# A change to a kernel

A Trainium2 kernel in raw Bass. Each change is traced through the code before it is run; then its result is given, and at the end why.

## The inputs

From the reference program:

~~~python
D_MODEL = 2048
BATCH = 1
SEQ = 512
DEPTH = 1
HEAD_DIM = 64
RWKV_WIDTH = 3 * D_MODEL // 8
POOL_WIDTH = D_MODEL // 4
SB_WIDTH = D_MODEL - RWKV_WIDTH - POOL_WIDTH
D_MIX = RWKV_WIDTH + POOL_WIDTH + SB_WIDTH
RWKV_HEADS = RWKV_WIDTH // HEAD_DIM
SB_HEADS = SB_WIDTH // HEAD_DIM
DECAY_RANK = 64
ICLR_RANK = 64
POOL_WINDOWS = (2, 4, 8, 16)
POOL_GROUPS = len(POOL_WINDOWS)
POOL_GROUP_WIDTH = POOL_WIDTH // POOL_GROUPS
SB_BLOCK = 128
RMS_EPS = 1e-6
GN_EPS = 64e-5
A_COLS = 4 * RWKV_WIDTH + DECAY_RANK + ICLR_RANK
B_COLS = 2 * POOL_WIDTH
C_COLS = 4 * SB_WIDTH
IN_COLS = A_COLS + B_COLS + C_COLS
_first_inputs = first_inputs
_narrow_inputs = first_inputs
DEPTH_2 = 2
CHUNK = 64
N_LEFT_CHUNKS = 8
BAND = (N_LEFT_CHUNKS + 1) * CHUNK
A_HEADS = 16
A_HEAD_DIM = 64
A_WIDTH = A_HEADS * A_HEAD_DIM
MAX_REL = 128
N_REL = 2 * MAX_REL + 1
S5_WIDTH = D_MODEL // 2
S5_GROUP = 16
S5_GROUPS = S5_WIDTH // S5_GROUP
S5_STATE = 64
DT_MIN = 0.001
DT_MAX = 0.1
EPS = 1e-6
def setup_inputs(seed=0):
    out = dict(first_inputs(seed))
    for name, value in second_inputs(seed + 1).items():
        if name != "x":
            out[name + "_2"] = value
    return out
def setup_inputs(seed=0):
    import zlib
    import numpy as np
    out = dict(_drawn_inputs(seed))
    spreads = {}
    factors = {'k_k': 7.946,
     'norm_even_g_2': 8.0,
     'w_in_even_2': 8.0,
     'rel_bias_2': 8.0,
     's5_lambda_re_2': 64.0,
     's5_lambda_im_2': 64.0,
     's5_log_dt_2': 64.0,
     's5_b_re_2': 64.0,
     's5_b_im_2': 64.0,
     's5_c_re_2': 64.0,
     's5_c_im_2': 64.0,
     's5_d_2': 8.0,
     'w_glu_2': 8.0,
     'b_glu_2': 30.462,
     'w_out_even_2': 8.0,
     'norm_odd_g_2': 8.0,
     'w_in_odd_2': 8.0,
     'b_forget_2': 8.0,
     'w_out_odd_2': 8.0}
    for name, (base, spread) in spreads.items():
        noise = np.random.default_rng([zlib.crc32(name.encode()), seed]).standard_normal(out[name].shape)
        drawn = base * np.exp(spread * noise) if base else spread * noise
        out[name] = __import__('jax').numpy.asarray(drawn.astype(out[name].dtype))
    for name, factor in factors.items():
        out[name] = (out[name] * factor).astype(out[name].dtype)
    return out
~~~

## The kernel

This version passes the check below. Parts that the changes do not touch are left out, as marked.

~~~python
from contextlib import ExitStack
import numpy as np
import concourse.bass as bass
from concourse import mybir
F32 = mybir.dt.float32
F32R = mybir.dt.float32r
I32 = mybir.dt.int32
ACT = mybir.ActivationFunctionType
ALU = mybir.AluOpType
AX = mybir.AxisListType
P = 128
T = 512
TB = T // P
D = 2048
KT = D // P
HK = KT // 2
# ... lines 17 to 20 left out
N_SB = N_POOL + 2 * POOL_GROUPS
# ... lines 22 to 24 left out
N_EVEN = N_ZB + 3 * EV_PAIRS
# ... lines 26 to 67 left out
HT = T // 2
# ... lines 69 to 93 left out
def slots(arena, first, count=1):
    return arena[:, first * T:(first + count) * T]
class Order:
    def __init__(self, eng, sem, base=0):
        self.eng, self.sem, self.base, self.turn, self.per, self.k = eng, sem, base, 0, 0, 0
# ... lines 99 to 108 left out
class Steps:
    def __init__(self, sem, names):
        self.sem, self.names = sem, names.split()
        assert len(set(self.names)) == len(self.names)
    def start(self, unit):
        self.unit, self.k = unit, 0
    def mark(self, ins, name):
        assert self.names[self.k] == name, (self.names[self.k], name)
        ins.then_inc(self.sem, 1)
        self.k += 1
    def finish(self):
        assert self.k == len(self.names), self.names[self.k]
    def wait(self, eng, name, unit):
        eng.wait_ge(self.sem, unit * len(self.names) + (self.names.index(name) + 1))
    def wait_before(self, eng, unit):
        if not (isinstance(unit, int) and unit == 0):
            eng.wait_ge(self.sem, unit * len(self.names))
def build_program(nc, stream, x, x_rows, params, consts, near_bias, lora, pool_w, s5_b, s5_c, out):
    with ExitStack() as ctx:
        def sb(name, shape, dt=F32):
# ... lines 129 to 151 stand in the diff
        first_raw = arena[:, 24 * T:28 * T].rearrange("p (h k c) -> p h k c", h=2, k=HK)
        mixed = nc.dram_tensor("mixed", (W7_UNITS, P, T), F32, kind="Internal").ap()
        residual = nc.dram_tensor("residual", (KT, P, T), F32, kind="Internal").ap()
# ... lines 155 to 216 left out
        def load_x(eng, part):
            f0, f1 = X_PARTS[part]
            eng.dma_start(mix[:, f0 * T:f1 * T], x[:, f0:f1, :].rearrange("p a t -> p (a t)")).then_inc(x_loaded[part], 16)
# ... lines 220 to 242 left out
        def gemm(pe, n, par, free=None, act_ready=None, halves=(0, 1), outputs=1, turned=0):
            for h in halves:
# ... lines 245 to 250 left out
                for j in range(HK):
# ... lines 252 to 256 left out
                    first = kt == 0
                    last = kt == (HK - 1 if outputs == 2 else KT - 1)
# ... lines 259 to 301 left out
        PLAIN = 9
# ... lines 303 to 310 left out
        def first_tensor(pe, n, norm):
# ... lines 312 to 317 left out
            for kt in range(PLAIN):
# ... lines 319 to 321 left out
                for tile in (n, n + 1):
                    _, mm = products(2 + tile - n, tile, kt, plain_hi[kt], plain_lo[kt], kt == 0, kt == PLAIN - 1)
# ... lines 324 to 340 left out
        def plain_round(act, norm, ft):
            nc.scalar.activation(plain_hi[ft], mix_tile(ft), ACT.Copy, scale=gain(norm, ft)).then_inc(plain_rounded, 1)
# ... lines 343 to 449 left out
        def tail_vector(dve):
            last = KT - 1
            def half(view, part):
                return view[:, HT * part:HT * part + HT]
            def add(part):
                dve.wait_ge(tail_pe, part + 1)
                nc.vector.tensor_tensor(half(mix_tile(last), part), half(ps[:, tail_bank(part), :], part),
                                        half(res_in[1], part), ALU.add).then_inc(tail_add, 1)
# ... lines 458 to 469 left out
            def scale(tiles, part):
# ... lines 471 to 498 left out
        def out_scalar(act, layer, n0):
# ... lines 500 to 532 left out
            for ft in range(6):
                nc.scalar.activation(slots(arena, ft), mix_tile(ft), ACT.Copy, scale=gain(3, ft)).then_inc(out_gained, 1)
            nc.scalar.activation(norm_st[:, 0, 0:1], eps[:, 1:2], ACT.Sqrt)
            act.wait_ge(norm_acc, KT * layer + KT - 2)
            for part in range(2):
# ... lines 538 to 541 left out
                nc.scalar.activation(norm_st[:, 0, four], ps[:, 7, four], ACT.Sqrt, bias=eps[:, 1:2],
                                     scale=1.0 / D).then_inc(tail_root, 1)
                act.wait_ge(tail_twin, part + 1)
                nc.scalar.activation(out_row[:, cols], tail_twins[part], ACT.Copy).then_inc(tail_copy, 1)
        def mix_round(act, tiles):
            for ft in tiles:
                nc.scalar.activation(act_hi[:, ft, :], mix_tile(ft), ACT.Copy).then_inc(mix_hi, 1)
# ... lines 549 to 558 left out
        def turned_round(act, tiles):
            for ft in tiles:
                nc.scalar.activation(act_hi[:, (ft + HK) % KT, :], mix_tile(ft), ACT.Copy).then_inc(mix_hi, 1)
        def turned_rest(dve, tiles):
            for ft in tiles:
                dve.wait_ge(mix_hi, KT + ft + 1)
                nc.vector.tensor_tensor(act_lo[:, (ft + HK) % KT, :], mix_tile(ft),
                                        act_hi[:, (ft + HK) % KT, :].bitcast(F32), ALU.subtract).then_inc(mix_lo, 1)
        def norm_scalar(act, norm):
            act.wait_ge(norm_mm, norm)
            nc.scalar.activation(norm_st[:, 0, :], ps[:, 7, 0:2 * TB], ACT.Sqrt, bias=eps[:, 1:2],
                                 scale=1.0 / D).then_inc(norm_root, 1)
# ... lines 571 to 579 left out
        def norm_vector(dve, norm):
# ... lines 581 to 591 left out
            def rest(i):
                ft = NORM_ORDER[i]
                dve.wait_ge(norm_hi, KT * norm + i + 1)
                nc.vector.tensor_tensor(act_lo[:, ft, :], norm_in[i % 4] if norm == 1 else mix_tile(ft),
                                        act_hi[:, ft, :].bitcast(F32), ALU.subtract).then_inc(norm_lo, 1)
# ... lines 597 to 608 left out
        def result_gpsimd(pool):
            pool.wait_ge(out_gained, 6)
            for part in range(2):
                pool.wait_ge(tail_copy, part + 1)
                for ft in range(6):
                    half = slots(arena, ft)[:, HT * part:HT * part + HT]
                    nc.gpsimd.tensor_tensor(half, half, out_row[:, HT * part:HT * part + HT],
                                            ALU.mult).then_inc(out_pool, 1)
        def cast(act, m, s, elsewhere=0):
# ... lines 618 to 626 left out
            nc.scalar.activation(w_hi[:, s, :, :], src[:, s % 2, :, :], ACT.Copy).then_inc(cast_done, 1)
# ... lines 628 to 672 left out
        def load_vector(dve):
            def rest(c):
                dve.wait_ge(cast_done, c + 1)
                src = (raw, first_raw)[c % 2]
                nc.vector.tensor_tensor(w_lo[:, RING[c % 4], :, :], src[:, c % 4 // 2, :, :],
                                        w_hi[:, RING[c % 4], :, :].bitcast(F32), ALU.subtract).then_inc(split_done, 1)
            behind = {0: 1, 3: 2, 5: 3, 12: 4, 15: 5}
            rest(0)
            for ft in range(KT):
                dve.wait_ge(x_hi, ft + 1)
                nc.vector.scalar_tensor_tensor(
                    out=act_lo[:, ft, :], in0=mix_tile(ft), scalar=gain(0, ft),
                    in1=act_hi[:, ft, :].bitcast(F32), op0=ALU.mult, op1=ALU.subtract).then_inc(x_lo, 1)
# ... lines 686 to 717 left out
        def load_scalar(act):
# ... lines 719 to 724 left out
            def hi(ft):
# ... lines 726 to 728 left out
                nc.scalar.activation(act_hi[:, ft, :], mix_tile(ft), ACT.Copy, scale=gain(0, ft)).then_inc(x_hi, 1)
# ... lines 730 to 746 left out
            nc.scalar.activation(x_st[:, 1, :], x_st[:, 0, :], ACT.Sqrt, bias=eps[:, 1:2], scale=1.0 / D).then_inc(x_root, 1)
# ... lines 748 to 752 left out
            for ft in range(KT):
# ... lines 754 to 758 left out
                nc.scalar.activation(act_hi[:, ft, :], norm_in[ft % 4], ACT.Copy).then_inc(norm_hi, 1)
# ... lines 760 to 835 left out
        sb_pe = Steps(sem("sb_pe"), "sumq sumk turn z0 z1 tri0 tri1 pv")
        sb_act = Steps(sem("sb_act"), "rootq rootk vn e0 l0 e1 h0 l1 h1 w0 w1 sqq sqk")
# ... lines 838 to 862 left out
        def sb_tensor(pe):
            A, V, S = sb_act, sb_dve, sb_pe
            def unit(u, more):
                n = u * 4 + N_SB
                S.start(u)
                first = Filler(pe, [(n + 2, (N_SB + 2) % 2), (n + 3, (N_SB + 3) % 2)])
# ... lines 869 to 926 left out
        def sb_scalar(act):
# ... lines 928 to 942 left out
            def unit(u, more):
# ... lines 944 to 947 left out
                A.mark(nc.scalar.activation(sb_rt[1], ps[:, 6, :], ACT.Sqrt, bias=eps[:, 1:2],
                                            scale=1.0 / 64), "rootk")
# ... lines 950 to 955 left out
                else:
                    last, par = N_OUT1 - 1, (N_SB + 3) % 2
                    cast(act, last * 2 + 4, (2 * par) % 4)
                    act.wait_ge(pe_half, last * 2 + 1)
                    mix_round(act, range(0, HK))
                    act.wait_ge(pe_half, last * 2 + 2)
# ... lines 962 to 986 left out
                if not more:
                    mix_round(act, range(13, KT - 1))
                    V.wait(act, "mix", u)
# ... lines 990 to 1041 left out
                V.mark(tt(mix_tile(u + 10), ps[:, 2, :], sb_gate, ALU.mult), "mix")
# ... lines 1043 to 1058 left out
        rw_shift = Steps(sem("rw_shift"), " ".join(f"d_{s_} d0_{s_} s_{s_}" for s_ in "rkvg"))
        rw_dve = Steps(sem("rw_dve"), "kk0 cs csp t kn rk kkmax kkrec kkspread qr_r pc kdt kk qr_k b bt bon ln lt0 z0 lt1 lt2 "
# ... lines 1061 to 1063 left out
        rw_up_pe = Steps(sem("rw_up_pe"), "w a")
        rw_up_act = Steps(sem("rw_up_act"), "sg a")
        rw_act = Steps(sem("rw_act"), "kksq p pinv pprev kkroot n_v n_kd n_kq n_b n_lx n_mq u1 u2 u3 u4 mv u5 gh0 gh1 "
                       "yown gs ysq vroot")
        rw_pe = Steps(sem("rw_pe"), "kksum bonus kkall t_v t_kd t_kq t_b ln lx mq u1 x1 z1 u2 x2 z2 u3 x3 z3 "
# ... lines 1069 to 1102 left out
        def over_blocks(view, width, count=BH):
# ... lines 1104 to 1321 left out
        def rwkv_scalar(act):
# ... lines 1323 to 1331 left out
            def unit(u, more):
# ... lines 1333 to 1396 left out
                A.mark(nc.scalar.activation(rw_vroot, ps[:, 7, 0:2 * NB], ACT.Sqrt, bias=eps[:, 2:3],
                                            scale=1.0 / 64), "vroot")
# ... lines 1399 to 1559 left out
                then(tt(mix_tile(u), rw_yc, rw_gate, ALU.mult), "mix")
# ... lines 1561 to 1568 left out
        ODD_SHIFT, ODD_SCALE = 28, float(P) ** -0.5
        MIX_PARTS = ((0, 2), (2, 4), (4, 8), (8, 12), (12, 15))
        at_q_in, at_k_in, at_v_in, at_gate = (slots(arena, j) for j in range(4))
        at_q, at_k, at_v = (slots(arena_r, 4 + j) for j in range(3))
        at_q_lo, at_k_lo, at_v_lo = (slots(arena_r, j) for j in (14, 22, 23))
        AT_PLACE = (0, P, 3 * P, 6 * P)
        at_p = slots(arena, 7, 3)[:, 0:ZW]
        at_pt_lo = slots(arena_r, 7, 3)[:, 0:ZW]
        at_pt = slots(arena_r, 10, 3)[:, 0:ZW]
        at_bias = slots(arena, 18, 8).rearrange("p (h k) -> p h k", k=256)
        FR = ODD_HEADS
        at_cum = slots(arena, 13)
        at_st = sb("at_st", [P, 3, TB])
# ... lines 1582 to 1591 left out
        od_pe = Steps(sem("od_pe"), "s vt tp pv")
        od_act = Steps(sem("od_act"), "vn e0 e1 e2 e3 sc0 sc1 sc2 sc3 pt gs")
        od_dve = Steps(sem("od_dve"), "dc0 dc1 dc2 dc3 diag mx0 mx1 mx2 mx3 vl rec pl mix qh qc kh kc")
        def half_k(view, token_half):
            return view[:, :, HT * token_half:HT * token_half + HT]
        def eight(view, first):
            return slots(view, first, 4).rearrange("p (j t) -> p j t", j=HK)
        mix_k, mix_k_r = (m[:, :].rearrange("p (k t) -> p k t", k=KT) for m in (mix, mix_r))
# ... lines 1600 to 1616 stand in the diff
        fold_pool = Steps(sem("fold_pool"), "l30 l31")
        for steps in (fold_sum, fold_act, fold_dve, fold_pool):
            steps.start(0)
        def four(view, q):
            return view[:, 4 * q:4 * q + 4, :]
        def fold_sums(dve, q, names):
            x11, x21, x22, x12 = (four(s_raw[n], q) for n in "2314")
            F, tt = fold_sum, nc.vector.tensor_tensor
            for name in names:
                if name == "1":
                    F.mark(tt(x22, x21, x22, ALU.add), f"s1{q}")
                elif name == "3":
                    F.wait(dve, f"s1{q}", 0)
                    F.mark(tt(x21, x11, x21, ALU.subtract), f"s3{q}")
                elif name == "2":
                    F.wait(dve, f"s3{q}", 0)
                    F.mark(tt(x11, x22, x11, ALU.subtract), f"s2{q}")
                else:
# ... lines 1635 to 1642 stand in the diff
            for q in range(2):
                fold_act.wait(pool, f"h3{q}", 0)
                fold_pool.mark(nc.gpsimd.tensor_tensor(four(s_lo["3"], q), four(s_raw["3"], q),
                                                       four(s_hi["3"], q).bitcast(F32), ALU.subtract), f"l3{q}")
        def fold_rest(dve, name, q):
# ... lines 1648 to 1650 left out
            fold_dve.mark(nc.vector.tensor_tensor(four(s_lo[name], q), four(s_raw[name], q),
                                                  four(s_hi[name], q).bitcast(F32), ALU.subtract), f"l{name}{q}")
        w7_loaded = {b: sem("w7_loaded" + b) for b in ("11", "21", "12", "22")}
        w7_hi = sem("w7_hi")
# ... lines 1655 to 1661 stand in the diff
        W7_ROLES = ({"11": 0, "21": 1, "12": 2, "22": 3}, {"11": 3, "21": 1, "12": 2, "22": 0})
        W7_SOURCE = ("11", "11", "11", "22", "12", "21", "11")
        W7_POOL = (0, 3, 4, 5, 6)
        W7_CAST = (1, 2, 4, 3, 5, 6, 7)
        OUT3_RAW = [w7_raw[r] for r in (0, 2, 1, 3)]
# ... lines 1667 to 1679 stand in the diff
            return isinstance(u, int) and u == 0 and pp == 0
        def w7_sync(sp):
            def fetch(p, role, pp):
# ... lines 1683 to 1686 left out
            def pair(u, pp):
                p = at_pair(u, pp)
                if not first_pair(u, pp):
# ... lines 1690 to 1692 left out
                if not first_pair(u, pp):
                    sp.wait_ge(w7_lo, p * 5 - 2)
                fetch(p, "12", pp)
                if not first_pair(u, pp):
# ... lines 1697 to 1705 left out
        def out3_sync(sp, load_to):
            last = W7_PAIRS - 1
            w7_prep.wait(sp, "T3", last)
            sp.wait_ge(w7_lo, 5 * last + 2)
            load_to(OUT3_RAW[0], N_OUT3, 0).then_inc(out3_loaded[0], 16)
            sp.wait_ge(mixed_stored, 16 * W7_UNITS)
            for part, product, first in ((0, 1, 26), (1, 1, 28), (2, 2, 18)):
                f0, f1 = MIX_PARTS[part]
                sp.wait_ge(w7_pe, 7 * last + product + 1)
                sp.dma_start(slots(arena, first, f1 - f0).rearrange("p (a t) -> p a t", t=T),
                             mixed[f0:f1, :, :].rearrange("a p t -> p a t")).then_inc(mix_loaded[part], 16)
                if part == 1:
                    sp.wait_ge(w7_lo, 5 * last + 3)
                    load_to(OUT3_RAW[1], N_OUT3, 1).then_inc(out3_loaded[1], 16)
            sp.wait_ge(w7_lo, 5 * last + 5)
            load_to(OUT3_RAW[2], N_OUT3 + 1, 0).then_inc(out3_loaded[2], 16)
# ... lines 1722 to 1728 stand in the diff
            act.wait_ge(w7_pe, 7 * W7_PAIRS - (1, 0, 3, 2)[i])
            nc.scalar.activation(w_hi[:, i, :, :], OUT3_RAW[i], ACT.Copy).then_inc(out3_hi, 1)
        def out3_gpsimd(pool):
            for i in OUT3_ORDER:
# ... lines 1733 to 1735 left out
                for k0 in (0, HK // 2):
                    part = slice(k0, k0 + HK // 2)
                    last = nc.gpsimd.tensor_tensor(w_lo[:, i, part, :], OUT3_RAW[i][:, part, :],
                                                   w_hi[:, i, part, :].bitcast(F32), ALU.subtract)
                last.then_inc(split_done, 2 if i == OUT3_ORDER[-1] else 1)
        def out3_vector(dve):
            dve.wait_ge(out3_hi, 2)
            nc.vector.tensor_tensor(w_lo[:, 2, :, :], OUT3_RAW[2], w_hi[:, 2, :, :].bitcast(F32),
                                    ALU.subtract).then_inc(at_first, 1)
        def out3_round(act, tiles):
            for ft in tiles:
                nc.scalar.activation(act_hi[:, ft, :], slots(arena, 26 + ft if ft < 4 else 14 + ft),
                                     ACT.Copy).then_inc(mix_hi, 1)
        def out3_rest(dve, tiles):
            for ft in tiles:
                dve.wait_ge(mix_hi, KT * 2 + ft + 1)
                nc.vector.tensor_tensor(act_lo[:, ft, :], slots(arena, 26 + ft if ft < 4 else 14 + ft),
                                        act_hi[:, ft, :].bitcast(F32), ALU.subtract).then_inc(mix_early, 1)
        def w7_product(pe, u, par, pp, i):
            p = at_pair(u, pp)
# ... lines 1756 to 1762 left out
            if i == 0:
                if first_pair(u, pp):
                    pe.wait_ge(evac_act, N_ODD + 3 - ODD_SHIFT)
                else:
                    w7_out.wait(pe, "c11", p - 1)
            elif i == 1:
                if first_pair(u, pp):
                    pe.wait_ge(evac_act, N_ODD + 4 - ODD_SHIFT)
                    fold_dve.wait(pe, "l11", 0)
                else:
                    w7_part.wait(pe, "c21", p - 1)
            else:
                if i < 5:
                    w7_part.wait(pe, ("x1", "x5", "x2")[i - 2], p)
                else:
                    w7_out.wait(pe, ("c12", "c22")[i - 5], p)
                if first_pair(u, pp) and i < 4:
# ... lines 1780 to 1792 stand in the diff
            p = at_pair(u, pp)
            if i in (0, 3, 5):
                act.wait_ge(w7_loaded[W7_SOURCE[i]], p * 16 + 16)
            else:
                w7_prep.wait(act, {1: "T1", 2: "T2", 4: "T3", 6: "T4"}[i], p)
            if first_pair(u, pp) and i < W7_RING:
                act.wait_ge(pe_half, 2 * (N_ODD + 2) + i + 1)
            else:
                act.wait_ge(w7_pe, p * 7 + (i - 3))
            nc.scalar.activation(w_hi[:, w7_slot(par, pp, i), :, :], w7_buffer(pp, W7_SOURCE[i]),
                                 ACT.Copy).then_inc(w7_hi, 1)
        def w7_part_out(act, u, pp, name):
            p = at_pair(u, pp)
            b, d = w7_banks(pp)
            scale = 1.0 if pp else ODD_SCALE
            if name == "x1":
                w7_part.start(p)
                act.wait_ge(w7_pe, p * 7 + 1)
                w7_part.mark(nc.scalar.activation(x1, b, ACT.Copy, scale=scale), name)
            elif name == "x5":
                act.wait_ge(w7_pe, p * 7 + 2)
# ... lines 1814 to 1843 stand in the diff
            b11, b21, b12, b22 = (w7_buffer(pp, r) for r in ("11", "21", "12", "22"))
            if name == "T1":
                K.start(p)
# ... lines 1847 to 1849 left out
            elif name == "T2":
# ... lines 1851 to 1853 left out
            elif name == "T3":
                K.mark(tt(b12, b22, b12, ALU.subtract), name)
            elif name == "T4":
# ... lines 1857 to 1860 left out
            else:
# ... lines 1862 to 1864 left out
                K.mark(tt(w_lo[:, slot, :, :], b11, w_hi[:, slot, :, :].bitcast(F32), ALU.subtract), name)
        def w7_gpsimd(pool):
            def unit(u, par):
                for pp in range(2):
                    for i in W7_POOL[first_pair(u, pp):]:
                        slot = w7_slot(par, pp, i)
                        pool.wait_ge(w7_hi, at_pair(u, pp) * 7 + W7_CAST[i])
                        for k0 in (0, HK // 2):
                            part = slice(k0, k0 + HK // 2)
                            last = nc.gpsimd.tensor_tensor(w_lo[:, slot, part, :],
                                                           w7_buffer(pp, W7_SOURCE[i])[:, part, :],
                                                           w_hi[:, slot, part, :].bitcast(F32), ALU.subtract)
                        last.then_inc(w7_lo, 1)
# ... lines 1878 to 1884 left out
        def attention_tensor(pe):
            A, V, S = od_act, od_dve, od_pe
            def turn(u):
# ... lines 1888 to 1895 stand in the diff
            def unit(u, par, more=True):
                S.start(u)
                def fill(pp, *which):
# ... lines 1899 to 1944 left out
        def attention_scalar(act):
# ... lines 1946 to 1957 left out
            def scaled(u):
                V.wait(act, "rec", u)
                for b in range(TB):
                    o, w = AT_PLACE[b], (b + 1) * P
                    A.mark(nc.scalar.activation(at_p[:, o:o + w], at_p[:, o:o + w], ACT.Copy,
                                                scale=at_st[:, 2, b:b + 1]), f"sc{b}")
# ... lines 1964 to 1966 left out
            def unit(u, par, last=False):
# ... lines 1968 to 1980 left out
                out(0, "x5")
# ... lines 1982 to 1985 left out
                out(0, "x2")
# ... lines 1987 to 1991 left out
                out(0, "c21")
                cast(1, 3)
                cast(1, 2)
                out(1, "x1")
                V.wait(act, "mix", u)
                act.dma_start(mixed[bass.ds(u, 1), :, :].rearrange("a p t -> (a p) t"), at_gate).then_inc(mixed_stored, 16)
                cast(1, 4)
                out(1, "x5")
                cast(1, 5)
                out(1, "x2")
                cast(1, 6)
                cast_next(0)
                if last:
                    act.wait_ge(w7_pe, at_pair(u, 1) * 7 + 5)
# ... lines 2006 to 2008 left out
                    out3_cast(act, 0)
                    out3_cast(act, 2)
                    act.wait_ge(mix_loaded[2], 16)
# ... lines 2012 to 2018 stand in the diff
                    out3_cast(act, 3)
                    out3_cast(act, 1)
                else:
                    out(1, "c21")
                A.finish()
            def last_unit(u):
# ... lines 2025 to 2034 left out
                V.wait(act, "mix", u)
                mix_round(act, (KT - 1,))
            evacuated(act, N_ODD + 2, lambda: nc.scalar.activation(at_v_in, ps[:, N_ODD % 2, :], ACT.Copy))
            w7_cast(act, 0, 0, 0, 0)
            fg.wait(act, "cum", 0)
            act.dma_start(decays, at_cum[0:ODD_HEADS, :]).then_inc(decay_stored, 16)
# ... lines 2041 to 2046 left out
            evacuated(act, N_ODD + 3, lambda: nc.scalar.activation(at_gate, ps[:, 1 - N_ODD % 2, :], ACT.Silu))
# ... lines 2048 to 2054 left out
        def attention_vector(dve):
# ... lines 2056 to 2059 left out
            def split(src, hi, lo, done):
                done(nc.vector.tensor_copy(hi, src), 0)
                done(tt(lo, src, hi.bitcast(F32), ALU.subtract), 1)
# ... lines 2063 to 2086 left out
            def gated(u, dst):
# ... lines 2088 to 2090 left out
                else:
                    A.wait(dve, "gs", u - 1)
                V.mark(tt(dst, ps[:, 6, :], at_gate, ALU.mult), "mix")
            def unit(u, par, last=False):
# ... lines 2095 to 2100 stand in the diff
                    decayed(u)
                prepare(u, par, 0, "T3")
# ... lines 2103 to 2115 stand in the diff
                prepare(u, par, 1, "T4")
                def done(names):
                    def mark(ins, j):
# ... lines 2119 to 2132 stand in the diff
            dve.wait_ge(w7_hi, 1)
            slot = w7_slot(0, 0, 0)
            tt(w_lo[:, slot, :, :], w7_buffer(0, "11"), w_hi[:, slot, :, :].bitcast(F32),
               ALU.subtract).then_inc(w7_lo, 1)
# ... lines 2137 to 2142 left out
            with dve.Fori(0, (W7_UNITS - 3) // 2) as two:
                for j in (1, 2):
                    unit(two * 2 + j, j % 2)
            unit(W7_UNITS - 2, 1)
# ... lines 2147 to 2152 stand in the diff
            decayed(u)
            largest(u)
            out3_rest(dve, range(4, HK))
            scaled(u)
# ... lines 2157 to 2163 left out
        ev_st = sb("ev_st", [P, 2, 3, TB])
        qk_loaded = [sem("qk_loaded0"), sem("qk_loaded1")]
        ev_turned = sem("ev_turned")
        ev_pe = Steps(sem("ev_pe"), "s0 s1 tp0 tp1 pv")
        ev_act = Steps(sem("ev_act"), " ".join(f"e{h}_{b}" for h in range(2) for b in EV_ORDER)
                       + " pt0 pt1")
        ev_copied = sem("ev_copied")
        ev_dve = Steps(sem("ev_dve"), " ".join(
            f"near{h} diag{h} " + " ".join(f"mx{h}_{b}" for b in EV_ORDER) for h in range(2)) + " "
            + " ".join(f"rec{h} " + " ".join(f"sc{h}_{b}" for b in range(TB)) for h in range(2)) + " mix")
# ... lines 2174 to 2177 left out
        def even_tensor(pe):
            A, V, S = ev_act, ev_dve, ev_pe
            def unit(u, j, more):
                n = u * 2 + N_EVEN
                S.start(u)
                def half(tile, h):
                    if more:
                        gemm(pe, n + 2 + tile, (N_EVEN + tile) % 2, free=(evac_act, n + (tile + 1 - EV_LAST)),
                             halves=(h,))
# ... lines 2187 to 2214 left out
                for kb in range(TB):
                    for h in range(2):
                        rows = slice(64 * h, 64 * h + 64)
                        o = ev_place(h, 3 - kb)
                        mm = pe.matmul(ps[rows, 2, kb * P:T], ev_v[:, kb * P + 64 * h:kb * P + 64 * h + 64],
                                       ev_pt[:, o:o + (TB - kb) * P], start=kb == 0, stop=kb == TB - 1,
                                       skip_group_check=True)
# ... lines 2222 to 2231 left out
            first, second = N_EVEN, N_EVEN + 1
# ... lines 2233 to 2248 left out
        def even_scalar(act):
# ... lines 2250 to 2257 left out
            def unit(u, j, more):
# ... lines 2259 to 2263 left out
                for h in range(2):
                    for b in EV_ORDER:
                        V.wait(act, f"mx{h}_{b or 2}", u)
# ... lines 2267 to 2279 left out
                if more:
                    S.wait(act, "pv", u)
                    values(u + 1)
                    if isinstance(u, int) and u == EV_PAIRS - 2:
                        act.wait_ge(pe_half, 2 * N_GLU - 1)
                        for i in range(HK):
                            nc.scalar.activation(act_hi[:, i, :], mix_tile(8 + i), ACT.Copy).then_inc(glu_hi, 1)
                    V.wait(act, "mix", u)
                    take(u + 1, 1)
                else:
                    turned_round(act, range(EV_PAIRS - 1))
                    glu_sigmoids(act, 1)
                    V.wait(act, "mix", u)
# ... lines 2293 to 2352 left out
                V.mark(tt(mix_tile(u), ps[:, 2, :], ev_gate, ALU.mult), "mix")
# ... lines 2354 to 2369 left out
        fg = Steps(sem("fg"), "y mn n e l ls cum")
# ... lines 2371 to 2373 left out
        def forget_scalar(act):
# ... lines 2375 to 2379 left out
            nc.scalar.activation(at_q_in, first_out[1], ACT.Copy, scale=ODD_SCALE).then_inc(evac_act, 1)
            nc.scalar.activation(at_q, first_out[1], ACT.Copy, scale=ODD_SCALE).then_inc(at_round, 1)
# ... lines 2382 to 2386 left out
            nc.scalar.activation(at_k, at_k_in, ACT.Copy).then_inc(at_round, 1)
# ... lines 2388 to 2393 left out
        def forget_vector(dve):
# ... lines 2395 to 2404 left out
            nc.vector.tensor_tensor(at_q_lo, at_q_in, at_q.bitcast(F32), ALU.subtract).then_inc(at_first, 1)
            dve.wait_ge(at_round, 2)
            nc.vector.tensor_tensor(at_k_lo, at_k_in, at_k.bitcast(F32), ALU.subtract).then_inc(at_first, 1)
# ... lines 2408 to 2443 left out
        s5_pe = Steps(sem("s5_pe"), "v direct y")
        s5_form = Steps(sem("s5_form"), "turn form")
        s5_copy = sem("s5_copy")
        s5_mat = Steps(sem("s5_mat"), "bt kd0 kd1 kd2 kd3")
        s5_tab = Steps(sem("s5_tab"), "sin abs cos")
        s5_pool = Steps(sem("s5_pool"), "a rd rs up ph lo pl cl")
        s5_make = Steps(sem("s5_make"), "b0 b1 b2 b3 br0 br1 bi0 bi1 c0 c1 c2 c3 cr0 cr1 ci0 ci1")
        s5_dve = Steps(sem("s5_dve"), "a0 a1 a2 a3 vr vi zr0 zr1 zr2 zr3 zi0 zi1 zi2 zi3 d0 d1 d2 d3 sr si")
# ... lines 2452 to 2460 left out
        def s5_tensor(pe):
            V, S, F = s5_dve, s5_pe, s5_form
            def states_in(i, later):
# ... lines 2464 to 2467 left out
                for e in range(2):
                    for j in range(S5_J):
                        w = (e * S5_J + S5_J - 1 - j) * P
                        for k in range(4):
                            rows = slice(32 * k, 32 * k + 32)
                            mm = pe.matmul(ps[:, 2 + k, e * P:(e + 1) * P], s5_bt[rows, w:w + P],
                                           s5_in[rows, j * P:(j + 1) * P], start=j == 0, stop=j == S5_J - 1,
                                           skip_group_check=True)
# ... lines 2476 to 2484 left out
            def states_out(i, par):
                V.wait(pe, "si", i)
                for j in range(S5_J):
                    for e in range(2):
                        for k in range(4):
                            rows = slice(32 * k, 32 * k + 32)
                            mm = pe.matmul(ps[rows, 6, j * P + 1:(j + 1) * P], s5_cx[par][:, e, j + 1, rows],
                                           s5_state[e][:, k * P:(k + 1) * P - 1], start=False, stop=e == 1,
                                           skip_group_check=True)
# ... lines 2494 to 2534 left out
        def s5_scalar(act):
# ... lines 2536 to 2560 left out
            def tables(i, par):
# ... lines 2562 to 2570 left out
                A.mark(nc.scalar.activation(s5_cos[par], s5_abs, ACT.Sin, bias=eps[:, 4:5],
                                            scale=-UNDER_2PI), "cos")
# ... lines 2573 to 2575 left out
            def spill(i, j, par):
                place, kept, bank = mix_tile(4 + par), spilled[par], (N_ZB + par) % 2
                first = isinstance(i, int) and 3 * i + j < 2
# ... lines 2579 to 2584 left out
                else:
                    taken(act, n, bank, lambda: nc.scalar.activation(place, ps[:, bank, :], ACT.Copy,
                                                                     scale=0.125 if j == 1 else 1.0))
# ... lines 2588 to 2618 left out
            nc.scalar.activation(s5_pw[0][:, 1, :], s5_w1, ACT.Sin, bias=eps[:, 4:5],
                                 scale=-1.0).then_inc(s5_pre_act, 1)
# ... lines 2621 to 2902 left out
        def _(sp):
# ... lines 2904 to 2941 left out
        def _(pool):
            for c, v in enumerate((64 * RMS_EPS, RMS_EPS, GN_EPS, 1.0, np.pi / 2)):
                last = nc.gpsimd.memset(eps[:, c:c + 1], float(v))
            last.then_inc(eps_set, 1)
            def rest(m, s, elsewhere=0):
                pool.wait_ge(cast_done, m + (1 - elsewhere))
                for k0 in (0, HK // 2):
                    part = slice(k0, k0 + HK // 2)
                    last = nc.gpsimd.tensor_tensor(w_lo[:, s, part, :], raw[:, s % 2, part, :],
# ... lines 2951 to 2974 left out
        def _(pe):
# ... lines 2976 to 2992 left out
        def _(act):
# ... lines 2994 to 3015 left out
        def _(dve):
# ... lines 3017 to 3103 left out
~~~

## The check

Each version is built for the chip and then run in the instruction-level simulator with its race detector on. The run must end, and the outputs must be finite and agree with the reference within bounds. A version can fail by a data race, a semaphore race, a deadlock, NaN or inf, wrong values, a read of memory that it has not written, or a refusal by the build. The simulator fills memory that was never written with NaN and refuses most reads of bytes that still belong to an earlier tile.

## Change 1, to the kernel above

~~~diff
--- before.py
+++ after.py
@@ -129,23 +129,22 @@
             return ctx.enter_context(nc.sbuf_tensor(name, shape, dt))
         def sem(name):
             return ctx.enter_context(nc.semaphore(name))
-        act_hi = sb("act_hi", [P, KT, T], F32R)
-        act_lo = sb("act_lo", [P, KT, T], F32R)
-        with nc.sbuf_tensor("mix_r", [P, KT * T], F32R) as rounded:
-            mix_r = rounded
-        mix = sb("mix", [P, KT * T])
+        acts = sb("acts", [P, 2 * KT * T], F32R)
+        act_hi, act_lo = (slots(acts, KT * j, KT).rearrange("p (k t) -> p k t", k=KT) for j in range(2))
+        with nc.sbuf_tensor("cells_r", [P, (KT + 30) * T], F32R) as rounded:
+            cells_r = rounded
+        cells = sb("cells", [P, (KT + 30) * T])
+        mix, mix_r = (slots(view, 0, KT) for view in (cells, cells_r))
+        arena, arena_r = (slots(view, KT, 30) for view in (cells, cells_r))
         raw = sb("raw", [P, 2, HK, P])
         w_hi = sb("w_hi", [P, 4, HK, P], F32R)
         w_lo = sb("w_lo", [P, 4, HK, P], F32R)
-        with nc.sbuf_tensor("arena_r", [P, 30 * T], F32R) as rounded:
-            arena_r = rounded
-        arena = sb("arena", [P, 30 * T])
         ident = sb("ident", [P, P])
         head_ones = sb("head_ones", [P, P])
         ones = sb("ones", [P, P])
         prm = sb("prm", [P, PRM_COLS])
         eps = sb("eps", [P, 8])
-        w7_x = sb("w7_x", [P, 3, HT])
+        w7_x = sb("w7_x", [P, 2, T])
         at_cmask = sb("at_cmask", [P, P])
         ps = ctx.enter_context(nc.psum_tensor("ps", [P, 8, T], F32))
         psf = ps[:, :, :].rearrange("p b t -> p (b t)")
@@ -1600,17 +1599,29 @@
         low_k, high_k = slice(0, HK), slice(HK, KT)
         s_raw = {"1": half_k(mix_k[:, high_k, :], 1), "2": half_k(mix_k[:, low_k, :], 0),
                  "3": half_k(mix_k[:, low_k, :], 1), "4": half_k(mix_k[:, high_k, :], 0)}
-        s_hi = {"1": eight(arena_r, 26), "2": eight(arena_r, 18), "3": half_k(act_hi[:, low_k, :], 1),
-                "4": half_k(act_lo[:, low_k, :], 1)}
+        s_hi = {"1": eight(arena_r, 26), "2": eight(arena_r, 18), "3": half_k(mix_k_r[:, high_k, :], 0),
+                "4": half_k(act_hi[:, low_k, :], 1)}
         s_lo = {"1": half_k(mix_k_r[:, high_k, :], 1), "2": half_k(mix_k_r[:, low_k, :], 0),
-                "3": half_k(mix_k_r[:, low_k, :], 1), "4": half_k(mix_k_r[:, high_k, :], 0)}
-        w7_acts = ((half_k(act_hi[:, low_k, :], 0), half_k(act_lo[:, low_k, :], 0)),
-                   (s_hi["1"], s_lo["1"]),
-                   (s_hi["2"], s_lo["2"]),
-                   (s_hi["4"], s_lo["4"]),
-                   (s_hi["3"], s_lo["3"]),
-                   (half_k(act_hi[:, high_k, :], 0), half_k(act_lo[:, high_k, :], 0)),
-                   (half_k(act_hi[:, high_k, :], 1), half_k(act_lo[:, high_k, :], 1)))
+                "3": half_k(mix_k_r[:, low_k, :], 1), "4": half_k(act_lo[:, low_k, :], 1)}
+        def every_half(first, half):
+            return [2 * first + 2 * j + half for j in range(HK)]
+        def every(first):
+            return [2 * first + j for j in range(HK)]
+        act_halves, cell_halves = (view[:, :].rearrange("p (s t) -> p s t", t=HT) for view in (acts, cells_r))
+        w7_places = ((act_halves, every_half(0, 0), every_half(KT, 0)),
+                     (cell_halves, every(KT + 26), every_half(HK, 1)),
+                     (cell_halves, every(KT + 18), every_half(0, 0)),
+                     (act_halves, every_half(0, 1), every_half(KT, 1)),
+                     (cell_halves, every_half(HK, 0), every_half(0, 1)),
+                     (act_halves, every_half(HK, 0), every_half(KT + HK, 0)),
+                     (act_halves, every_half(HK, 1), every_half(KT + HK, 1)))
+        def w7_hi_of(i, j):
+            view, hi, _ = w7_places[i]
+            return view[:, hi[j], :]
+        def w7_both(i, j):
+            view, hi, lo = w7_places[i]
+            first, second = sorted((hi[j], lo[j]))
+            return view[:, first:second + 1:second - first, :]
         fold_sum = Steps(sem("fold_sum"), "s10 s30 s20 s40 s11 s31 s21 s41")
         fold_act = Steps(sem("fold_act"), "h10 h20 h11 h21 h40 h41 h30 h31")
         fold_dve = Steps(sem("fold_dve"), "l10 l11 l20 l21 l40 l41")
@@ -1635,8 +1646,10 @@
                     F.wait(dve, f"s2{q}", 0)
                     F.mark(tt(x12, x12, x11, ALU.subtract), f"s4{q}")
         def fold_round(act, name, q):
-            if name in "34":
+            if name == "4":
                 act.wait_ge(pe_half, 2 * (N_ODD + 3) + 1)
+            elif name == "3":
+                fold_dve.wait(act, f"l4{q}", 0)
             fold_sum.wait(act, f"s{name}{q}", 0)
             fold_act.mark(nc.scalar.activation(four(s_hi[name], q), four(s_raw[name], q), ACT.Copy), f"h{name}{q}")
         def fold_gpsimd(pool):
@@ -1655,7 +1668,7 @@
         w7_lo = sem("w7_lo")
         w7_pe = sem("w7_pe")
         w7_prep = Steps(sem("w7_prep"), "T1 l1 T2 l2 T3 T4")
-        w7_out = Steps(sem("w7_out"), "c12 c22 c11")
+        w7_out = Steps(sem("w7_out"), "c12 f12 c22 f22 c11 f11 f21")
         w7_part = Steps(sem("w7_part"), "x1 x5 x2 c21")
         w7_raw = [raw[:, 0, :, :], raw[:, 1, :, :]] + [
             slots(arena, j, 2).rearrange("p (k c) -> p k c", k=HK) for j in (15, 24)]
@@ -1667,13 +1680,13 @@
         OUT3_ORDER = (0, 3, 1)
         out3_loaded = [sem(f"out3_loaded{i}") for i in range(4)]
         out3_hi = sem("out3_hi")
-        x1, x5, x2 = (w7_x[:, j, :] for j in range(3))
+        x1, x2, x5 = w7_x[:, 0, :], w7_x[:, 1, :], at_cum
         def w7_buffer(pp, role):
             return w7_raw[W7_ROLES[pp][role]]
         def w7_slot(par, pp, i):
             return (7 * (2 * par + pp) + i) % W7_RING
         def w7_banks(pp):
-            return ps[:, pp, 0:HT], ps[:, 1 - pp, 0:HT]
+            return ps[:, pp, :], ps[:, 1 - pp, :]
         def at_pair(u, pp):
             return u * 2 + pp
         def first_pair(u, pp):
@@ -1722,7 +1735,7 @@
             load_to(OUT3_RAW[3], N_OUT3 + 1, 1).then_inc(out3_loaded[3], 16)
             for part in (3, 4):
                 f0, f1 = MIX_PARTS[part]
-                sp.wait_ge(w7_pe, 7 * last + 4)
+                sp.wait_ge(w7_pe, 7 * last + 5)
                 sp.dma_start(mix_k[:, f0:f1, :], mixed[f0:f1, :, :].rearrange("a p t -> p a t")).then_inc(mix_loaded[part], 16)
         def out3_cast(act, i):
             act.wait_ge(out3_loaded[i], 16)
@@ -1780,13 +1793,12 @@
                     fold_dve.wait(pe, ("l21", "l41")[i - 2], 0)
                 if first_pair(u, pp) and i == 4:
                     fold_pool.wait(pe, "l31", 0)
-            hi, lo = w7_acts[i]
+            halves = dst.rearrange("p (a t) -> p a t", a=2)
             first = i in (0, 1, 5)
             for j in range(HK):
-                pe.matmul(dst, w_hi[:, slot, j, :], hi[:, j, :], start=first and j == 0, stop=False,
+                pe.matmul(halves, w_hi[:, slot, j, :], w7_both(i, j), start=first and j == 0, stop=False,
                           skip_group_check=True)
-                pe.matmul(dst, w_lo[:, slot, j, :], hi[:, j, :], start=False, stop=False, skip_group_check=True)
-                mm = pe.matmul(dst, w_hi[:, slot, j, :], lo[:, j, :], start=False, stop=j == HK - 1,
+                mm = pe.matmul(dst[:, 0:HT], w_lo[:, slot, j, :], w7_hi_of(i, j), start=False, stop=j == HK - 1,
                                skip_group_check=True)
             mm.then_inc(w7_pe, 1)
         def w7_cast(act, u, par, pp, i):
@@ -1814,30 +1826,45 @@
                 w7_part.mark(nc.scalar.activation(x5, d, ACT.Copy), name)
             elif name == "x2":
                 act.wait_ge(w7_pe, p * 7 + 3)
+                if not first_pair(u, pp):
+                    w7_out.wait(act, "f21", p - 1)
                 w7_part.mark(nc.scalar.activation(x2, b, ACT.Copy), name)
             else:
                 act.wait_ge(w7_pe, p * 7 + 7)
-                w7_part.mark(nc.scalar.activation((at_q_in, at_v_in)[pp][:, HT:T], b, ACT.Copy, scale=scale), name)
+                w7_part.mark(nc.scalar.activation(x2, b, ACT.Copy, scale=scale), name)
                 w7_part.finish()
         def w7_sum_out(dve, u, pp, name):
             p = at_pair(u, pp)
             b, d = w7_banks(pp)
-            second = (at_k_in, at_gate)[pp]
+            first, second = ((at_q_in, at_k_in), (at_v_in, at_gate))[pp]
+            add = nc.vector.tensor_tensor
             if name == "c12":
                 w7_out.start(p)
                 if pp:
                     dve.wait_ge(mixed_stored, u * 16 + 16)
                 w7_part.wait(dve, "x2", p)
                 dve.wait_ge(w7_pe, p * 7 + 4)
-                w7_out.mark(nc.vector.tensor_tensor(second[:, 0:HT], d, x2, ALU.add), name)
+                w7_out.mark(add(second, d, x2, ALU.add), name)
+            elif name == "f12":
+                w7_out.wait(dve, "c12", p)
+                w7_out.mark(add(second[:, 0:HT], second[:, 0:HT], second[:, HT:T], ALU.add), name)
             elif name == "c22":
                 dve.wait_ge(w7_pe, p * 7 + 5)
-                w7_out.mark(nc.vector.tensor_tensor(second[:, HT:T], b, x5, ALU.add), name)
-            else:
+                w7_out.mark(add(x5, b, x5, ALU.add), name)
+            elif name == "f22":
+                w7_out.wait(dve, "c22", p)
+                w7_out.mark(add(second[:, HT:T], x5[:, 0:HT], x5[:, HT:T], ALU.add), name)
+            elif name == "c11":
                 dve.wait_ge(w7_pe, p * 7 + 6)
                 w7_out.mark(nc.vector.scalar_tensor_tensor(
-                    out=(at_q_in, at_v_in)[pp][:, 0:HT], in0=d, scalar=1.0 if pp else ODD_SCALE, in1=x1,
-                    op0=ALU.mult, op1=ALU.add), name)
+                    out=first, in0=d, scalar=1.0 if pp else ODD_SCALE, in1=x1, op0=ALU.mult, op1=ALU.add), name)
+            elif name == "f11":
+                w7_out.wait(dve, "c11", p)
+                w7_out.mark(add(first[:, 0:HT], first[:, 0:HT], first[:, HT:T], ALU.add), name)
+            else:
+                w7_out.wait(dve, "f11", p)
+                w7_part.wait(dve, "c21", p)
+                w7_out.mark(add(first[:, HT:T], x2[:, 0:HT], x2[:, HT:T], ALU.add), name)
                 w7_out.finish()
         def w7_vector(dve, u, par, pp, name):
             p, K, tt = at_pair(u, pp), w7_prep, nc.vector.tensor_tensor
@@ -1888,8 +1915,7 @@
                 if isinstance(u, int) and u == 0:
                     pe.wait_ge(evac_act, N_ODD + 3 - ODD_SHIFT)
                 else:
-                    w7_out.wait(pe, "c11", at_pair(u, -1))
-                    w7_part.wait(pe, "c21", at_pair(u, -1))
+                    w7_out.wait(pe, "f21", at_pair(u, -1))
                 for b in range(TB):
                     mm = pe.transpose(ps[:, 7, b * P:(b + 1) * P], at_v_in[:, b * P:(b + 1) * P], ident[:])
                 S.mark(mm, "vt")
@@ -2012,7 +2038,7 @@
                     out3_round(act, range(4, 5))
                     out(1, "c21")
                     out3_round(act, range(5, HK))
-                w7_out.wait(act, "c22", at_pair(u, 1))
+                w7_out.wait(act, "f22", at_pair(u, 1))
                 A.mark(nc.scalar.activation(at_gate, at_gate, ACT.Silu), "gs")
                 cast_next(1)
                 if last:
@@ -2095,6 +2121,7 @@
                 V.start(u)
                 prepare(u, par, 0, "T2")
                 if not (isinstance(u, int) and u == 0):
+                    w7_sum_out(dve, u - 1, 1, "f21")
                     decayed(u)
                 prepare(u, par, 0, "l2")
                 if isinstance(u, int) and u == 0:
@@ -2103,13 +2130,15 @@
                 largest(u)
                 prepare(u, par, 0, "T4")
                 scaled(u)
-                w7_sum_out(dve, u, 0, "c12")
-                w7_sum_out(dve, u, 0, "c22")
+                for name in ("c12", "f12", "c22", "f22"):
+                    w7_sum_out(dve, u, 0, name)
                 turned(u)
                 prepare(u, par, 1, "T1")
                 w7_sum_out(dve, u, 0, "c11")
+                w7_sum_out(dve, u, 0, "f11")
                 prepare(u, par, 1, "l1")
                 prepare(u, par, 1, "T2")
+                w7_sum_out(dve, u, 0, "f21")
                 prepare(u, par, 1, "l2")
                 gated(u, at_gate)
                 prepare(u, par, 1, "T3")
@@ -2119,14 +2148,15 @@
                         V.mark(ins, names[j])
                         V.wait(dve, names[j], u)
                     return mark
-                w7_part.wait(dve, "c21", at_pair(u, 0))
+                w7_out.wait(dve, "f21", at_pair(u, 0))
                 split(at_q_in, at_q, at_q_lo, done(("qh", "qc")))
                 split(at_k_in, at_k, at_k_lo, done(("kh", "kc")))
-                w7_sum_out(dve, u, 1, "c12")
-                w7_sum_out(dve, u, 1, "c22")
+                for name in ("c12", "f12", "c22", "f22"):
+                    w7_sum_out(dve, u, 1, name)
                 if not last:
                     prepare(u + 1, 1 - par, 0, "T1")
                 w7_sum_out(dve, u, 1, "c11")
+                w7_sum_out(dve, u, 1, "f11")
                 if not last:
                     prepare(u + 1, 1 - par, 0, "l1")
                 V.finish()
@@ -2147,6 +2177,7 @@
             unit(W7_UNITS - 1, 0, True)
             u = ODD_HEADS - 1
             V.start(u)
+            w7_sum_out(dve, u - 1, 1, "f21")
             out3_rest(dve, range(2))
             out3_vector(dve)
             out3_rest(dve, range(2, 4))
~~~

### Trace

1. Hunks in order.
- Allocation: `act_hi`/`act_lo` become views of `acts`; `mix`/`arena` become views of `cells` (alias `cells_r`); `w7_x` goes from [P,3,HT] to [P,2,T].
- `s_hi["3"]` moves to mix high tiles half 0, `s_hi["4"]` to `act_hi` low half 1, `s_lo["4"]` to `act_lo` low half 1; `w7_places`, `w7_hi_of`, `w7_both` replace `w7_acts`.
- `fold_round`: name "3" waits `l4{q}` in place of `pe_half`.
- `w7_out` has 7 steps.
- `x5` becomes `at_cum` (arena slot 13); `w7_banks` spans whole banks 0 and 1.
- `out3_sync`: parts 3, 4 wait `7*last+5`.
- `w7_product`: two matmuls per j.
- `w7_part_out`: x2 waits `f21` of p-1; c21 writes `x2`.
- `w7_sum_out`: fold steps f12, f22, f11, f21.
- `turn` waits `f21`; "gs" waits `f22`; the vector unit issues the new steps.

2. Space. `acts` is 65536 bytes, as the two tensors before; `cells` is 46×2048 = 94208 bytes, as before. `w7_x` grows from 3072 to 4096 bytes. Growth is 1024 bytes; the total cannot be formed from the printed lines.

3. Operand places, in halves of 256 elements. `s_hi["1"]` is arena slots 26-29, cell halves 84..91 = `every(42)`; `s_lo["1"]` is tile 8+j half 1 = 17+2j = `every_half(HK,1)`. For "2": 68+j and 2j. For "4": acts halves 1+2j and 33+2j. For "3": 16+2j and 1+2j. Products 0, 5, 6 give 2j/32+2j, 16+2j/48+2j, 17+2j/49+2j. All match `s_hi`/`s_lo`. The largest step is (84-17)×256 = 17152 elements, under the 32768 that the Trainium skill, "SBUF — State Buffer", gives as too large for the 16-bit step, and it stays within the row. The output is 512 fp32, one bank.

4. Does `sorted` swap hi and lo? For products 1, 2, 4 the lo index is smaller, so columns 0:HT take `w_hi·lo` and HT:T take `w_hi·hi`. The `w_lo·hi` term goes to 0:HT. Every result is folded as the sum of both halves, so the order drops out. `start` is set only on a matmul that writes the whole bank, so both halves are overwritten before accumulation.

5. Fold arithmetic. x1, x5, x2 copy 512 columns. c12 writes all of `second`, f12 folds into 0:HT, f22 then writes HT:T from `x5`; f11 and f21 do the same for `first`. Scale stays on c21, c11 and x1. The same three terms are summed as before.

6. `s_hi["3"]` overwrites `s_raw["4"]`. Readers are h4q (ACT) and l4q (DVE). `fold_dve.wait(act, f"l4{q}", 0)` orders the write behind l4q, which reads `s_hi["4"]` and so follows h4q. The wait inside `fold_rest` is left out. ACT order is h40 h41 h30 h31, so l4q does not depend on h3q. `s_lo["4"]` now lands in `act_lo`, which PE reads until `pe_half` 2(N_ODD+3)+1; h4q carries that wait and l4q follows h4q. Parts 3, 4 load mix tiles 8..14; product 4 reads tiles 8..15 half 0, and `7*last+5` counts product 4 complete.

7. Bank and step order for pair p. The step counts are 7p+1..7p+7, issued c12 f12 c22 f22 c11 f11 f21 for p = 0, 1; for u = 1, f21 of pair 1 (value 14) comes at the head of the unit, and pair 29 is closed after the last unit. The order matches the names. c21 overwrites `x2` after `w7_pe` 7p+7; product 6 waits c22, whose count includes c12, the reader of `x2`. x2 of pair p waits f21 of p-1, the other reader. x1 of pair p follows product 0, which waits c11 of p-1.

8. Cycle? DVE f21 of pair 0 waits c21, which needs product 6, hence cast (0,6) and T4 of pair 0, issued earlier on DVE. In the printed ACT order `out(0, "c21")` stands before `cast(1, 3)`, `cast(1, 2)`, `out(1, "x1")` and the "mix" wait, so it needs nothing that DVE issues after f21. f21 of pair 1 at the next unit needs `out(1, "c21")`, which follows `cast_next(1)`, needing T1 of the next unit, issued before. PE `turn` waits f21, preceded on DVE by `prepare T2`, whose waits are left out. No cycle appears in the printed lines.

9. `x5 = at_cum`. Is slot 13 still in use? `at_pt` covers slots 10-12 and `at_q_lo` slot 14, so neither overlaps. The forget stage writes `at_cum`, and ACT issues `act.dma_start(decays, at_cum[0:ODD_HEADS, :]).then_inc(decay_stored, 16)`. The first new write is `out(0, "x5")` in unit 0, on ACT, all 128 partitions, with the single wait `act.wait_ge(w7_pe, p * 7 + 2)`, value 2. The Trainium skill, "DMA: Bandwidth & Descriptors", states that only the completion semaphore orders a DMA; issuing from the same engine does not. The question is whether a chain leads from `decay_stored` to that write.

10. The chain. `decay_stored` is waited by whoever reads `decays` back; those lines are left out. On DVE, `decayed(u)` is skipped for u = 0 at the head of the unit, and the lines of `decayed` are left out. On ACT, lines 1968-1980 stand before x5 and lines 2041-2046 and 2048-2054 after the store; all are left out. The printed waits of products 0 and 1 for the first pair are `evac_act` and `fold_dve "l11"`: neither names `decay_stored`. The step names show the steady chain dc0..dc3, diag, mx, e0..e3, and x5 sits after about a dozen ACT lines of the unit, where e0..e3 come second in `od_act`. The exponentials wait on mx, which follows dc, which needs the decays that were stored. `od_act` places only "pt" and "gs" after sc0..sc3, and `scaled` on DVE precedes c12, which waits x2. That places the e steps near x5 but does not print their order. The change adds no wait of its own here.

11. Later uses of slot 13. x5 of pair p overwrites what f22 of p-1 read. Product 1 of p waits c21 of p-1, and product 0 waits c11 of p-1, whose count includes f22; matmuls complete in order, so `w7_pe` 7p+2 covers it. c22 reads x5 after the c12 wait on "x2", which counts x5. c11 now writes all of `first`; c12 all of `second`. Earlier, HT:T was written later than 0:HT, and the readers of the old contents read both halves, so the waits guarding 0:HT guard the whole slot; `mixed_stored` still guards `at_gate`. "gs" waits f22, and `split` waits f21, which counts f22.

12. Weighing. Indices, sums, bank reuse and step counts close on printed lines. No fault is certain. The riskiest new access with a printed guard is the write of `s_hi["3"]` over `s_raw["4"]`, closed by `fold_dve.wait(act, f"l4{q}", 0)`. The open item is the first x5 write against the `decays` store, whose deciding lines are left out; were it unordered the failure would be a data race. Space and the strided fp32r moving operand are smaller build risks. The forecast is a pass, with moderate confidence.

Verdict before the run: it passes the check (chance of passing: 57 in 100).

### Result

The version passed the check. It also gave the right result on a Trainium2 chip.

## Why change 1 passed

A near version read memory that it had not written, or went out of bounds:

~~~text
RuntimeError: Attempt to read data for sbuf tensor blocks_r (id: 6) accessed memory that's potentially conflicting with
  - act_hi (line 129, 
~~~

From that version to this one:

~~~diff
--- before.py
+++ after.py
@@ -130,14 +130,11 @@
         def sem(name):
             return ctx.enter_context(nc.semaphore(name))
-        with nc.sbuf_tensor("blocks_r", [P, (3 * KT + 30) * T], F32R) as rounded:
-            blocks_r = rounded
-        act_hi = sb("act_hi", [P, KT, T], F32R)
-        act_lo = sb("act_lo", [P, KT, T], F32R)
-        with nc.sbuf_tensor("mix_r", [P, KT * T], F32R) as rounded:
-            mix_r = rounded
-        mix = sb("mix", [P, KT * T])
-        with nc.sbuf_tensor("arena_r", [P, 30 * T], F32R) as rounded:
-            arena_r = rounded
-        arena = sb("arena", [P, 30 * T])
+        acts = sb("acts", [P, 2 * KT * T], F32R)
+        act_hi, act_lo = (slots(acts, KT * j, KT).rearrange("p (k t) -> p k t", k=KT) for j in range(2))
+        with nc.sbuf_tensor("cells_r", [P, (KT + 30) * T], F32R) as rounded:
+            cells_r = rounded
+        cells = sb("cells", [P, (KT + 30) * T])
+        mix, mix_r = (slots(view, 0, KT) for view in (cells, cells_r))
+        arena, arena_r = (slots(view, KT, 30) for view in (cells, cells_r))
         raw = sb("raw", [P, 2, HK, P])
         w_hi = sb("w_hi", [P, 4, HK, P], F32R)
@@ -1603,26 +1600,27 @@
         s_raw = {"1": half_k(mix_k[:, high_k, :], 1), "2": half_k(mix_k[:, low_k, :], 0),
                  "3": half_k(mix_k[:, low_k, :], 1), "4": half_k(mix_k[:, high_k, :], 0)}
-        s_hi = {"1": eight(arena_r, 26), "2": eight(arena_r, 18), "3": half_k(act_hi[:, low_k, :], 1),
-                "4": half_k(act_lo[:, low_k, :], 1)}
+        s_hi = {"1": eight(arena_r, 26), "2": eight(arena_r, 18), "3": half_k(mix_k_r[:, high_k, :], 0),
+                "4": half_k(act_hi[:, low_k, :], 1)}
         s_lo = {"1": half_k(mix_k_r[:, high_k, :], 1), "2": half_k(mix_k_r[:, low_k, :], 0),
-                "3": half_k(mix_k_r[:, low_k, :], 1), "4": half_k(mix_k_r[:, high_k, :], 0)}
-        at_hi, at_lo, at_mix, at_arena = (2 * KT * j for j in range(4))
+                "3": half_k(mix_k_r[:, low_k, :], 1), "4": half_k(act_lo[:, low_k, :], 1)}
         def every_half(first, half):
-            return [first + 2 * j + half for j in range(HK)]
+            return [2 * first + 2 * j + half for j in range(HK)]
         def every(first):
-            return [first + j for j in range(HK)]
-        w7_places = ((every_half(at_hi, 0), every_half(at_lo, 0)),
-                     (every(at_arena + 2 * 26), every_half(at_mix + KT, 1)),
-                     (every(at_arena + 2 * 18), every_half(at_mix, 0)),
-                     (every_half(at_lo, 1), every_half(at_mix + KT, 0)),
-                     (every_half(at_hi, 1), every_half(at_mix, 1)),
-                     (every_half(at_hi + KT, 0), every_half(at_lo + KT, 0)),
-                     (every_half(at_hi + KT, 1), every_half(at_lo + KT, 1)))
-        half_blocks = blocks_r[:, :].rearrange("p (s t) -> p s t", t=HT)
+            return [2 * first + j for j in range(HK)]
+        act_halves, cell_halves = (view[:, :].rearrange("p (s t) -> p s t", t=HT) for view in (acts, cells_r))
+        w7_places = ((act_halves, every_half(0, 0), every_half(KT, 0)),
+                     (cell_halves, every(KT + 26), every_half(HK, 1)),
+                     (cell_halves, every(KT + 18), every_half(0, 0)),
+                     (act_halves, every_half(0, 1), every_half(KT, 1)),
+                     (cell_halves, every_half(HK, 0), every_half(0, 1)),
+                     (act_halves, every_half(HK, 0), every_half(KT + HK, 0)),
+                     (act_halves, every_half(HK, 1), every_half(KT + HK, 1)))
         def w7_hi_of(i, j):
-            return half_blocks[:, w7_places[i][0][j], :]
+            view, hi, _ = w7_places[i]
+            return view[:, hi[j], :]
         def w7_both(i, j):
-            first, second = sorted(places[j] for places in w7_places[i])
-            return half_blocks[:, first:second + 1:second - first, :]
+            view, hi, lo = w7_places[i]
+            first, second = sorted((hi[j], lo[j]))
+            return view[:, first:second + 1:second - first, :]
         fold_sum = Steps(sem("fold_sum"), "s10 s30 s20 s40 s11 s31 s21 s41")
         fold_act = Steps(sem("fold_act"), "h10 h20 h11 h21 h40 h41 h30 h31")
@@ -1649,6 +1647,8 @@
                     F.mark(tt(x12, x12, x11, ALU.subtract), f"s4{q}")
         def fold_round(act, name, q):
-            if name in "34":
+            if name == "4":
                 act.wait_ge(pe_half, 2 * (N_ODD + 3) + 1)
+            elif name == "3":
+                fold_dve.wait(act, f"l4{q}", 0)
             fold_sum.wait(act, f"s{name}{q}", 0)
             fold_act.mark(nc.scalar.activation(four(s_hi[name], q), four(s_raw[name], q), ACT.Copy), f"h{name}{q}")
@@ -1736,5 +1736,5 @@
             for part in (3, 4):
                 f0, f1 = MIX_PARTS[part]
-                sp.wait_ge(w7_pe, 7 * last + 4)
+                sp.wait_ge(w7_pe, 7 * last + 5)
                 sp.dma_start(mix_k[:, f0:f1, :], mixed[f0:f1, :, :].rearrange("a p t -> p a t")).then_inc(mix_loaded[part], 16)
         def out3_cast(act, i):
~~~

The most fragile point is the new moving operand `w7_both(i, j)`: one access pattern that spans a hi half and a lo half, so both must lie in one tensor. The deciding rule comes from the message and the check's description, not a skill page: the simulator refuses most reads of bytes that still belong to another tensor.

In the near version `half_blocks` was a view of `blocks_r`, a tensor released before `act_hi`, `act_lo`, `mix` and `arena` were allocated over its bytes. Product 0 read `every_half(at_hi, 0)` through `blocks_r`, bytes written under `act_hi`; the printed part of the message names these two tensors and is cut off after `act_hi`. The refused instruction is not printed; product 0 is likely.

Here `acts = sb("acts", [P, 2 * KT * T], F32R)` makes `act_hi`, `act_lo` and `act_halves` views of one tensor, so products 0, 3, 5 and 6 read under the writer's name. Products 1, 2 and 4 read `cell_halves`, a view of `cells_r`, and their printed writers `s_hi` and `s_lo` go through `arena_r` and `mix_k_r`, also `cells_r`. The `s_hi`/`s_lo` moves put pairs "3" and "4" each in one tensor; `fold_dve.wait(act, f"l4{q}", 0)` and `7 * last + 5` guard the reused mix bytes. The original kernel was protected by reading `w7_acts` through the writers' own views. The near version on a chip: not run.

The trace in hindsight. One number is false: step 3 gives (84-17)×256 = 17152 elements as the largest step, but product 2 at j = 0 pairs half 68 with half 0, so the largest step is 68×256 = 17408, which is still under 32768. Step 3 came closest to deciding it: the indices match `s_hi`/`s_lo` (84..91, 17+2j), but it never stated that each pair is written and read under one tensor name, the rule the near version broke. Step 12 therefore named a real but different risk, the `l4{q}` wait. Steps 6 and 8 rested partly on left-out waits; step 10 rested on left-out lines and step names. The pass with the race detector on settles, for the simulator, the first `x5` write against the `decays` store. The build settles the extra 1024 bytes and the strided fp32r operand, and the chip run gave the right result.

To carry over. When one access pattern is made to span two buffers in a kernel that aliases SBUF through released tensors, check for each operand that the bytes were last written through a view of the same tensor that the read uses; matching offsets alone do not show this.
